# A change to a kernel

A Trainium2 kernel in raw Bass. Each change is traced through the code before it is run; then its result is given, and at the end why.

## The inputs

From the reference program:

~~~python
D_MODEL = 2048
BATCH = 1
SEQ = 256
DEPTH = 1
CHUNK = 64
HEAD_DIM = 128
N_HEADS_SB = 8
N_HEADS_CA = 8
W_SB = N_HEADS_SB * HEAD_DIM
W_CA = N_HEADS_CA * HEAD_DIM
LEFT_CHUNKS = 8
BAND = (LEFT_CHUNKS + 1) * CHUNK
REL_CLIP = 128
N_REL = REL_CLIP + CHUNK
Q_BLOCK = 128
D_FF = -(-8 * D_MODEL // (3 * 256)) * 256
D_PLE = 256
EPS = 1e-6
NEG = -1e30
IN_COLS = 3 * W_SB + 3 * W_CA + 2 * D_MODEL
DEPTH_2 = 2
N_MEM = 256
SC_WIDTH = 1024
SC_KERNEL = 3
SSD_HEADS = 32
SSD_HEAD_DIM = 64
SSD_WIDTH = SSD_HEADS * SSD_HEAD_DIM
SSD_STATE = 128
SSD_GROUPS = 4
SSD_CONV = 4
SSD_CHUNK = 128
SSD_CONV_DIM = SSD_WIDTH + 2 * SSD_GROUPS * SSD_STATE
DT_MIN = 0.001
DT_MAX = 0.1
MLA_HEADS = 16
MLA_Q_RANK = 768
MLA_KV_RANK = 512
MLA_NOPE = 128
MLA_ROPE = 64
MLA_V = 128
MLA_WIDTH = MLA_HEADS * MLA_V
ROPE_THETA = 10000.0
MEM_HEADS = 4
MEM_HEAD_DIM = 128
MEM_WIDTH = MEM_HEADS * MEM_HEAD_DIM
EVEN_IN = sum(EVEN_SPLITS)
EVEN_OUT = SC_WIDTH + SSD_WIDTH + MEM_WIDTH
def setup_inputs(seed=0):
    out = dict(first_inputs(seed))
    for name, value in second_inputs(seed + 1).items():
        if name != "x":
            out[name + "_2"] = value
    return out
def setup_inputs(seed=0):
    import zlib
    import numpy as np
    out = dict(_drawn_inputs(seed))
    spreads = {}
    factors = {'g_ple': 5.52,
     'mem_norm_w_2': 8.0,
     'ssd_conv_b_2': 6.653,
     'mem_k0_2': 3.869,
     'mem_v0_2': 3.078,
     'norm1_w_2': 6.241,
     'mla_q_norm_w_2': 8.0,
     'mla_kv_norm_w_2': 8.0,
     'mem_k1_2': 3.312}
    for name, (base, spread) in spreads.items():
        noise = np.random.default_rng([zlib.crc32(name.encode()), seed]).standard_normal(out[name].shape)
        drawn = base * np.exp(spread * noise) if base else spread * noise
        out[name] = __import__('jax').numpy.asarray(drawn.astype(out[name].dtype))
    for name, factor in factors.items():
        out[name] = (out[name] * factor).astype(out[name].dtype)
    return out
~~~

## The kernel

This version passes the check below. Parts that the changes do not touch are left out, as marked.

~~~python
from contextlib import ExitStack
import numpy as np
import concourse.bass as bass
from concourse import mybir
F32 = mybir.dt.float32
F32R = mybir.dt.float32r
I32 = mybir.dt.int32
ALU = mybir.AluOpType
ACT = mybir.ActivationFunctionType
AX = mybir.AxisListType
P = 128
TOK = 256
TH = TOK // P
D = 2048
NBW = 512
# ... lines 16 to 25 left out
EVW = 10272
# ... lines 27 to 55 left out
SQ = 32
# ... lines 57 to 77 left out
def program(nc, io, ctx):
# ... lines 79 to 82 left out
    def sem(name):
        return ctx.enter_context(nc.semaphore(name))
# ... lines 85 to 90 left out
    AT, WD = 48 * K, 80 * K
# ... lines 92 to 102 left out
    x3_t = pair("x3_t", 16, WD)
# ... lines 104 to 145 left out
    z_t = pair("z_t", 28, WD + 32 * K)
# ... lines 147 to 156 left out
     bm_t, cbm, zt, yb) = row_of(
# ... lines 158 to 166 left out
    dec, u_in, cv, xs, xdt, xde, st = row_of(
# ... lines 168 to 184 left out
    ybuf, = row_of(WD, ("ybuf", [P, TH, D], F32))
# ... lines 186 to 205 left out
    res, fin = row_of(WD + 60 * K, ("res", [P, 4, TH, NBW], F32), ("fin", [P, D], F32))
    acc = [ctx.enter_context(nc.psum_tensor(f"acc{n}", [P, NBW], F32)) for n in range(4)]
    turn = [ctx.enter_context(nc.psum_tensor(f"turn{n}", [P, NBW], F32)) for n in range(2)]
# ... lines 209 to 212 left out
    d_x = [dram(f"d_x{n}", (TOK, D)) for n in range(3)]
    d_h = dram("d_h", (TOK, NBW))
# ... lines 215 to 218 left out
    d_x4 = dram("d_x4", (TOK, D))
# ... lines 220 to 222 left out
    def halves(a):
        return a.rearrange("(t p) n -> p t n", p=P)
# ... lines 225 to 229 left out
    tile_ready = sem("tile_ready")
    tile_moved = [sem(f"tile_moved{s}") for s in range(2)]
    xin_landed = [sem(f"xin_landed{s}") for s in range(2)]
    H_MOVES = 16 + 4 * 16
    MEM_C = ((0, 1), (1, 2), (2, 4), (4, 6), (6, 8))
# ... lines 235 to 241 stand in the diff
    turn_hi = sem("turn_hi")
    turn_lo = sem("turn_lo")
    squared = sem("squared")
    sum_ready = sem("sum_ready")
    mean_ready = sem("mean_ready")
# ... lines 247 to 282 left out
    s_xs, s_cbm, s_xdt, s_xde, s_min = (sem(f"s_{n}") for n in ("xs", "cbm", "xdt", "xde", "min"))
    s_dec, s_st, s_state, s_m, s_xd, s_y = (sem(f"s_{n}") for n in ("dec", "st", "state", "m", "xd", "y"))
    s_ya, s_yb, s_zth, s_zs, s_yg, s_sq = (sem(f"s_{n}") for n in ("ya", "yb", "zth", "zs", "yg", "sq"))
    s_gm, s_gr, s_tile = (sem(f"s_{n}") for n in ("gm", "gr", "tile"))
# ... lines 287 to 297 left out
    TURN = {"mem": 0, "x": 4, "mix": 8, "ffn": 12, "ffo": 16, "ple": 27, "x3": 31,
            "sy": 35, "x4": 39, "oy": 43}
    STORED = {"mem": 0, "win": 2, "mix": 12, "ffo": 14, "gate": 16, "l2": 18,
              "sc": 24, "eout": 28, "omem": 30, "uq": 31, "ukv": 34, "oout": 38}
# ... lines 302 to 304 left out
    def natural(a):
        return a.rearrange("p (c b i) -> p c b i", c=4, i=SQ)
    def regrouped(a, on=True):
        return a.rearrange("p (b c i) -> p c b i", b=4, i=SQ) if on else natural(a)
# ... lines 309 to 341 left out
    def _(pool):
# ... lines 343 to 384 left out
        for n in range(4):
# ... lines 386 to 388 left out
            if n == 3:
                pool.wait_ge(turn_lo, 2 * TURN["mem"] + 2 + 2)
# ... lines 391 to 398 left out
        pool.dma_start(pl_row[:, :, :], halves(io["p"])).then_inc(late_in, 16)
# ... lines 400 to 414 left out
        def load_head(j, J, m):
# ... lines 416 to 422 left out
            pool.dma_start(v_h[j][:, :, :], halves(src)).then_inc(at_loaded[j], 16)
# ... lines 424 to 455 left out
        def load_blocks(dst, src, n):
            pool.wait_ge(turned, 2 * n)
            for b in range(P // SQ):
                pool.dma_start(dst[b * SQ:(b + 1) * SQ, :, :],
                               src[:, b * P:(b + 1) * P].rearrange("(a j) n -> j a n", j=SQ)).then_inc(blocks_in, 16)
        for n in range(BY_DVE["out"]):
            pool.wait_ge(tile_ready, n + 3)
            pool.dma_start(halves(d_h), tile[0][:, :, :]).then_inc(blocks_in, 16)
            pool.wait_ge(blocks_in, OUT_MOVES * n + 16)
# ... lines 465 to 481 left out
        for n in range(11):
            pool.wait_ge(sums_out, B0["ffn"] + 2 * n + 1 + 3)
            pool.dma_start(halves(d_h), tile[0][:, :, :]).then_inc(cols_in, 16)
            pool.wait_ge(cols_in, H_MOVES * n + 64 + 16)
            pool.wait_ge(turned, 2 * (TURN["ffo"] + n))
            for b in range(P // SQ):
                pool.dma_start(h_b[b * SQ:(b + 1) * SQ, :, :],
                               d_h[:, b * P:(b + 1) * P].rearrange("(a j) n -> j a n", j=SQ)).then_inc(cols_in, 16)
# ... lines 490 to 499 left out
        ev_v = halves(d_ev)
# ... lines 501 to 512 left out
        for b in range(2):
            store_block(ev_v, "ein", b, 0, At(b), b)
        all_stored(STORED["l2"] + 1)
        load_mem(0, 0, 0, d_ev)
        def ein_pair(i, last):
            store_block(ev_v, "ein", 2, i, At(2, i, 2), 0)
# ... lines 519 to 521 left out
            store_block(ev_v, "ein", 3, i, At(3, i, 2), 1)
# ... lines 523 to 545 left out
        all_stored(STORED["l2"] + 6)
        def load_short(j):
            for b in range(P // SQ):
                w = 6144 + 2048 * j + NBW * b
                pool.dma_start(sc_in[b * SQ:(b + 1) * SQ, :, :, :].rearrange("p a k n -> p a (k n)"),
# ... lines 551 to 556 stand in the diff
            store_block(ev_v, "sc", 2 * i, 0, At(12 + 2 * i), 0)
            if not last:
                pool.wait_ge(s_y, g.times(1))
                load_ac(g)
                pool.wait_ge(s_yg, g.times(1))
                load_z(g)
            if last:
                pool.wait_ge(s_y, 4)
                all_stored(STORED["sc"] + 2)
# ... lines 566 to 568 left out
            store_block(ev_v, "sc", 2 * i + 1, 0, At(13 + 2 * i), 1)
# ... lines 570 to 582 left out
        om_v = halves(d_om)
# ... lines 584 to 592 left out
        q_v, kv_v = halves(d_q), halves(d_kv)
# ... lines 594 to 658 left out
    def _(pe):
# ... lines 660 to 693 left out
        def turn_tile(n, src, ready, value):
            pe.wait_ge(ready, value)
            for h in range(2):
                pe.wait_ge(turn_lo, n.times(2, h + 1))
# ... lines 698 to 702 left out
                mm.then_inc(turned, 1)
        def source(turns, k):
            if k % 2 == 0:
                pe.wait_ge(turn_lo, 2 * (turns + k // 2) + 4)
# ... lines 707 to 710 left out
        pe.sem_inc(turned, 16)
# ... lines 712 to 714 left out
        for b in range(4):
            pe.wait_ge(sums_out, B0["mem"] + b + 1)
            for k in range(8):
                pe.wait_ge(turn_lo, 2 * TURN["mem"] + 2 + k + 1)
# ... lines 719 to 780 left out
        before = residual("mix", m_t, 8, TURN["mix"], TURN["ffn"], (sums_out, B0["mix"] + 3 + 3),
                          lambda: turn_tile(At(TURN["mix"] + 3), tile[0], tile_ready, 6))
# ... lines 783 to 793 left out
        before = residual("ffo", ff_t, 22, TURN["ffo"], TURN["ple"], (sums_out, B0["ffo"] + 3 + 3), None)
# ... lines 795 to 798 left out
        before = residual("gate", x_t, 8, TURN["ple"], TURN["x3"], (tile_ready, 4 + 3 + 3), before)
# ... lines 800 to 839 left out
        def pair_of(stage, b0, i, per, units, src, chunk, beside=None, turns=None, before=None):
            for b in range(2):
                n = blk(stage, b0 + b, i)
                pe.wait_ge(sums_out, n.times(1, 1))
                for k in range(units):
                    if before and (b, k) == (0, TURN_AT):
                        before()
                    if turns is not None:
                        source(turns, k)
                    if beside:
                        beside(units * b + k)
                    unit(At(U0[stage] + units * (b0 + b) + k, i, 2 * units), src, chunk + UCH * k, n.k % 2,
                         k == 0, k == units - 1)
        pair_of("ein", 0, 0, 0, 8, x3_t, 0, None, TURN["x3"], before)
        with pe.Fori(0, 4) as i:
            pair_of("ein", 2, i, 1, 8, x3_t, 0, lambda p: mem_job(0, At(0, i, 1), p - 6))
# ... lines 856 to 858 left out
        for c in range(16):
            w = slice(32 * c, 32 * c + P)
            x_hi, x_lo = (x3_t[x][:, c, :] for x in range(2))
# ... lines 862 to 882 left out
        pair_of("ez", 0, 0, 0, 8, x3_t, 0, time_steps)
        def ssd(p, g):
            n = At(g)
            if p == 7:
                pe.wait_ge(dt_v, 7)
                pe.wait_ge(s_yb, n.times(1, 1))
                pe.wait_ge(s_silu, n.times(1, 1))
                for t in range(TH):
                    for c in range(4):
                        mm = nc.tensor.transpose(turn[t][:, c * P:(c + 1) * P], cv[:, c, t * P:(t + 1) * P],
                                                 ident[:, :])
                mm.then_inc(s_xt, 1)
                nc.tensor.transpose(ps_s[:, 0:P], cv[:, 4, 0:P], ident[:, :])
                for t in range(TH):
                    w = slice(t * P, (t + 1) * P)
                    mm = nc.tensor.matmul(ps_s[:, (1 + t) * P:(2 + t) * P], cv[:, 4, w], cv[:, 5, w],
                                          start=True, stop=True)
                mm.then_inc(s_cb, 1)
            if p == 9:
                pe.wait_ge(s_xde, n.times(1, 1))
                nc.tensor.matmul(ps_s[:, :], bm_t[:, :], xde[:, :], start=True, stop=True).then_inc(s_st, 1)
            if p == 11:
                pe.wait_ge(s_m, n.times(1, 1))
                pe.wait_ge(s_xd, n.times(1, 1))
                pe.wait_ge(s_state, n.times(1, 1))
                for t in range(TH):
                    for h in range(HG):
                        w = slice(h * SP_, (h + 1) * SP_)
                        nc.tensor.matmul(turn[t][:, w], dec[:, t, h * P:(h + 1) * P], xdt[:, t, w],
                                         start=True, stop=True)
                pe.wait_ge(turn_lo, 2 * (TURN["sy"] + g) + 2)
# ... lines 914 to 920 stand in the diff
                        for t in range(TH):
                            at = (2 * h + c) * P
# ... lines 923 to 934 stand in the diff
            if k == 0:
                pe.wait_ge(sums_out, B0["eout"] + b + 1)
            turn_group(q, 3)
            if q == 6:
                pe.wait_ge(turn_lo, 2 * TURN["x4"] + 2)
# ... lines 940 to 942 left out
            unit(At(U0["eout"] + q), z_t, UCH * k, (B0["eout"] + b) % 2, k == 0, k == 13)
        for b in range(2, 4):
            pe.wait_ge(sums_out, B0["eout"] + b + 1)
            for k in range(14):
                unit(At(U0["eout"] + 14 * b + k), z_t, UCH * k, (B0["eout"] + b) % 2, k == 0, k == 13)
# ... lines 948 to 955 left out
        def latents(h):
# ... lines 957 to 959 left out
            for c in range(2):
                for t in range(TH):
                    at = (2 * h + c) * P
                    mm = nc.tensor.transpose(turn[h % 2][:, (c * TH + t) * P:(c * TH + t + 1) * P],
# ... lines 964 to 976 left out
        pair_of("omem", 0, 0, 0, 8, x_t, 0, omem_beside)
# ... lines 978 to 995 left out
        def latent_heads(p):
# ... lines 997 to 1034 left out
            for n in range(4):
                for h in range(2):
                    if p == GATED + 8 * n + 2 * h:
                        pe.wait_ge(l_tile, n + 1)
                        pe.wait_ge(turn_lo, 2 * (TURN["oy"] + n) + h + 2)
# ... lines 1040 to 1044 left out
                        mm.then_inc(turned, 1)
# ... lines 1046 to 1052 left out
        for b in range(4):
            n = B0["oout"] + b
            pe.wait_ge(sums_out, n + 1)
            for k in range(10 if b < 3 else 10 - SPLIT_T):
                if b == 0:
                    latent_heads(32 + k)
                    if k >= 2:
                        pe.wait_ge(turn_lo, 2 * TURN["oy"] + k - 1 + 2)
# ... lines 1061 to 1063 left out
    def _(act):
# ... lines 1065 to 1075 left out
        def high(n, dst, b, g=None):
            for h in range(2):
                act.wait_ge(turned, n.times(2, h + 1))
# ... lines 1079 to 1087 left out
        def high_blocks(n, src, dst, b, g=None):
            act.wait_ge(turned, 2 * (n + 1))
            if g is None:
                at = dst[0][:, 4 * b:4 * b + 4, :].rearrange("p c t -> p (c t)")
                last = nc.scalar.activation(at, src[:, :], ACT.Copy)
            else:
                for c in range(4):
                    last = nc.scalar.activation(dst[0][:, 4 * b + c, :], src[:, c * TOK:(c + 1) * TOK], ACT.Copy,
                                                scale=gain[:, g + 4 * b + c:g + 4 * b + c + 1])
            last.then_inc(turn_hi, 2)
# ... lines 1098 to 1205 left out
        def residual(stage, units, turns, dst, g, col, count, ready, before, gate=None):
# ... lines 1207 to 1238 left out
        before = residual("mix", 8, TURN["ffn"], x_t, 32, 16, 8, from_sums("mix"),
                          at_turn(lambda: high(At(TURN["mix"] + 3), m_t, At(3))))
        def high_ffn(n, i):
            act.wait_ge(turned, At(TURN["ffo"] + n, i, 1).times(2, 2))
# ... lines 1243 to 1260 left out
        before = residual("ffo", 22, TURN["ple"], x_t, 48, 24, 12, from_sums("ffo"),
                          lambda k: high_ffn(10, 0) if k == 8 else None)
# ... lines 1263 to 1278 left out
        before = residual("gate", 8, TURN["x3"], x3_t, 64, 40, 16, lambda b: (tile_ready, 4 + b + 3),
                          at_turn(before), ple_gate)
# ... lines 1281 to 1287 left out
        def mem_job(n, J, p, dst, chunk):
            _, qk_, pr_, pt_, y_, th_, sm_ = mbuf[n]
            qkv_ = mqkv[n][J.k % len(mqkv[n])]
            if p == 0:
                act.wait_ge(m_qk_ps, J.times(1, 1))
                nc.scalar.activation(qk_[:, :], turn[0][:, :], ACT.Copy).then_inc(m_qk, 1)
# ... lines 1294 to 1311 left out
        with act.Fori(0, 4) as i:
            for b in range(2):
                splits("ein", 8, 16 + 8 * b, i, 16,
                       lambda k: mem_job(0, At(0, i, 1), 8 * b + k - 6, z_t, At(16, i, 1).times(1)))
                scaled(At(U0["ein"] + 16 + 8 * b + 7, i, 16), b, b, At(STORED["l2"] + 1, i, 1).times(16, 16), scal)
# ... lines 1317 to 1346 left out
        def ssd(p, g):
            n, i, last_group = At(g), g, g == 3
            if p == 0:
                act.wait_ge(s_ut, n.times(1, 1))
                for c in range(6):
                    ch = At(c + 4 * g) if c < 4 else At(12 + 4 * (c - 3) + g)
                    last = nc.scalar.activation(cv[:, c, :], u_t[:, c, :], ACT.Identity,
                                                scale=col2[:, bass.ds(ch.times(1, 96), 1)],
                                                bias=col2[:, bass.ds(ch.times(1, 120), 1)])
                last.then_inc(s_tap, 1)
            if p == 3 and g:
                open_decays(n)
            if p == 4:
                act.wait_ge(s_conv, n.times(3, 3))
                nc.scalar.activation(th[:, :], cv[:, :, :].rearrange("p c t -> p (c t)"), ACT.Tanh)\
                    .then_inc(s_th, 1)
            if p == 5:
                act.wait_ge(s_z, n.times(16, 16))
                nc.scalar.activation(zth[:, :, :], zt[:, :, :], ACT.Tanh, scale=0.5).then_inc(s_zth, 1)
            if p == 7:
                act.wait_ge(s_xt, n.times(1, 1))
                for t in range(TH):
                    last = nc.scalar.activation(xs[:, t, :], turn[t][:, :], ACT.Copy)
                last.then_inc(s_xs, 1)
            if p == 9:
                act.wait_ge(s_st, n.times(1, 1))
                nc.scalar.activation(st[:, :], ps_s[:, :], ACT.Copy).then_inc(s_state, 1)
            if p == 12:
                act.wait_ge(s_yg, n.times(1, 1))
                for t in range(TH):
                    last = nc.scalar.activation(zth[:, t, :], yb[:, t, :], ACT.Square,
                                                accum_out=g_ss[:, t:t + 1])
                last.then_inc(s_sq, 1)
            if p in (14, 15) and not last_group:
# ... lines 1381 to 1387 stand in the diff
                        last = nc.scalar.activation(z_t[0][:, ch, :], ps_y[:, c * TOK:(c + 1) * TOK], ACT.Copy,
                                                    scale=gain[:, 96 + ch:97 + ch])
# ... lines 1390 to 1397 stand in the diff
                scaled(At(U0["sc"] + 16 * g + 8 * b + 7), b, b, 16 * (STORED["sc"] + g + 1), scal)
        def short(k, j):
            if k == 7 * j + 5:
                act.wait_ge(c_u, j + 1)
                nc.scalar.activation(sc_in[:, :, 2, :], sc_in[:, :, 3, :], ACT.Tanh, scale=0.5).then_inc(c_th, 1)
            if k == 7 * j + 11:
                act.wait_ge(c_y, j + 1)
                nc.scalar.activation(z_t[0][:, 20 + 4 * j:24 + 4 * j, :].rearrange("p c t -> p (c t)"),
# ... lines 1406 to 1409 left out
        def eout_beside(b, k):
            if k == TURN_AT:
                eout_tile(b - 1)
            if (b, k - 1) in X4_AT:
                n = X4_AT[b, k - 1]
                high_blocks(TURN["x4"] + n, r_t, x_t, n, 80)
# ... lines 1416 to 1418 left out
        for q in range(28):
            high_group(q, 3)
# ... lines 1421 to 1450 left out
        def omem_beside(p):
            if p in (2, 4, 6, 8, 10):
                h = p // 2 - 1
                act.wait_ge(lat_ps, h + 1)
                for c in range(2):
                    last = nc.scalar.activation(lat_t[0][:, 2 * h + c, :], turn[h % 2][:, c * TOK:(c + 1) * TOK],
# ... lines 1457 to 1481 left out
        def latent_heads(p):
            if p == 0:
                mem_job(1, At(7), 7, o_t, 19)
            for J in range(16):
                s, q = J % 2, p - 2 * J
                if q == 0:
                    if J % 2 == 0:
                        act.wait_ge(l_qr_ps, J // 2 + 1)
                        nc.scalar.activation(lr[J // 2 % 2][:, :], turn[1][:, 0:TOK], ACT.Copy).then_inc(l_qr, 1)
# ... lines 1491 to 1497 left out
            for n in range(4):
                for h in range(2):
                    if p == GATED + 8 * n + 2 * h:
                        act.wait_ge(turned, 2 * (TURN["oy"] + n) + h + 1)
# ... lines 1502 to 1526 left out
        for t in range(TH):
# ... lines 1528 to 1536 left out
            for b in range(2, 4):
                act.wait_ge(fin_act, 2 * t + b - 1)
                act.dma_start(halves(io["out"])[:, t, b * NBW:(b + 1) * NBW], res[:, b, t, :]).then_inc(act_moved, 16)
    @block.vector
    def _(dve):
# ... lines 1542 to 1553 left out
        def low(n, dst, b, g=None):
            for h in range(2):
# ... lines 1556 to 1570 left out
                last.then_inc(turn_lo, 1)
        def turn_blocks(n, count, src, dst):
            dve.wait_ge(blocks_in, count)
            dve.wait_ge(turn_lo, 2 * n + 2)
            nc.vector.transpose(dst[:, :].rearrange("p (c a i) -> p c a i", c=4, i=SQ),
                                src[:, :, :].rearrange("p a (c i) -> p c a i", c=4)).then_inc(turned, 2)
        def low_blocks(n, src, dst, b, g=None):
            dve.wait_ge(turn_hi, 2 * (n + 1))
            if g is None:
                w = slice(4 * b, 4 * b + 4)
                last = nc.vector.tensor_tensor(dst[1][:, w, :].rearrange("p c t -> p (c t)"), src[:, :],
                                               dst[0][:, w, :].rearrange("p c t -> p (c t)").bitcast(F32),
                                               ALU.subtract)
            else:
                for c in range(4):
                    last = nc.vector.scalar_tensor_tensor(
                        out=dst[1][:, 4 * b + c, :], in0=src[:, c * TOK:(c + 1) * TOK],
                        scalar=gain[:, g + 4 * b + c:g + 4 * b + c + 1],
                        in1=dst[0][:, 4 * b + c, :].bitcast(F32), op0=ALU.mult, op1=ALU.subtract)
            last.then_inc(turn_lo, 2)
        def mean_squares(r, col, count):
            dve.wait_ge(squared, count)
            nc.vector.tensor_reduce(total[:, 2 * r:2 * r + 2],
                                    stat[:, col:col + 8].rearrange("p (t b) -> p t b", t=TH),
                                    AX.X, ALU.add).then_inc(sum_ready, 1)
            dve.wait_ge(sum_ready, r + 1)
        def norm(r, col, count):
            mean_squares(r, col, count)
            nc.vector.tensor_scalar(mean[:, 2 * r:2 * r + 2], total[:, 2 * r:2 * r + 2], 1.0 / D, EPS,
                                    ALU.mult, ALU.add).then_inc(mean_ready, 1)
# ... lines 1601 to 1603 left out
        dve.sem_inc(turn_lo, 2)
# ... lines 1605 to 1611 left out
        dve.sem_inc(s_yb, 1)
# ... lines 1613 to 1616 left out
        def low_cols(dst, src, chunk, g, n):
# ... lines 1618 to 1622 left out
            last.then_inc(turn_lo, 1)
# ... lines 1624 to 1651 left out
        def attend(p, i):
            for j in range(4):
# ... lines 1654 to 1660 left out
                if p == HEAD_AT_UNIT[j] + 1:
# ... lines 1662 to 1666 left out
                    nc.vector.scalar_tensor_tensor(out=z[kind][:, :], in0=ps_s[:, 0:H3], scalar=SCALE,
                                                   in1=more, op0=ALU.mult, op1=ALU.add).then_inc(at_z, 1)
# ... lines 1669 to 1674 left out
                if p == HEAD_AT_UNIT[j] + 2 and kind == "sb":
# ... lines 1676 to 1682 left out
                    nc.vector.tensor_tensor_scan(left[:, H3 - 1:P - 1:-1], ones[:, :],
                                                 drop[:, H3 - 1:P - 1:-1], 0.0,
                                                 ALU.mult, ALU.add).then_inc(at_scan, 1)
# ... lines 1686 to 1696 left out
                if p == HEAD_AT_UNIT[j] + 5:
                    dve.wait_ge(at_pt_ps, J.times(1, 1))
                    nc.vector.tensor_copy(p_t[s][:, :], turn[1][:, 0:H3]).then_inc(at_pt, 1)
# ... lines 1700 to 1713 left out
        for n in range(4):
# ... lines 1715 to 1729 left out
            dve.wait_ge(turned, 2 * (TURN["mix"] + n))
# ... lines 1731 to 1738 left out
        def residual(stage, units, turns, dst, g, add, before, norm_of=None):
# ... lines 1740 to 1758 left out
        def add_to(stage, units):
            def add(b):
# ... lines 1761 to 1772 left out
        before = residual("mix", 8, TURN["ffn"], x_t, 32, add_to("mix", 8),
                          at_turn(lambda: low(At(TURN["mix"] + 3), m_t, At(3))))
# ... lines 1775 to 1794 left out
        def next_ffn(p, n, i):
            if p == 6:
                dve.wait_ge(cols_in, At(n, i, 1).times(H_MOVES, 64 + H_MOVES))
                nc.vector.transpose(h_t[:, :].rearrange("p (c a i) -> p c a i", c=4, i=SQ),
                                    h_b[:, :, :].rearrange("p a (c i) -> p c a i", c=4)).then_inc(turned, 2)
            if p == 9:
                dve.wait_ge(turn_hi, At(TURN["ffo"] + n, i, 1).times(2, 2))
                w = bass.ds(At(n, i, 1).times(4), 4)
                nc.vector.tensor_tensor(ff_t[1][:, w, :].rearrange("p c t -> p (c t)"), h_t[:, :],
                                        ff_t[0][:, w, :].rearrange("p c t -> p (c t)").bitcast(F32),
                                        ALU.subtract).then_inc(turn_lo, 2)
# ... lines 1806 to 1809 left out
        before = residual("ffo", 22, TURN["ple"], x_t, 48, add_to("ffo", 22), lambda k: next_ffn(k, 10, 0))
# ... lines 1811 to 1832 left out
        before = residual("gate", 8, TURN["x3"], x3_t, 64, ple_add, at_turn(before), (3, 24, 16))
        def mem_job(n, J, p, dst, chunk):
# ... lines 1835 to 1848 left out
            if p == 4:
                dve.wait_ge(m_pt_ps, J.times(1, 1))
                nc.vector.tensor_copy(pt_[:, :], turn[1][:, :]).then_inc(m_pt, 1)
# ... lines 1852 to 1890 left out
        def time_steps(p):
# ... lines 1892 to 1894 left out
            if p == 2:
                dve.wait_ge(pe_once, 2)
                dve.wait_ge(cc, 3)
                for t in range(TH):
                    w = slice(32 * t, 32 * t + 32)
                    last = nc.vector.scalar_tensor_tensor(out=dtz[:, w], in0=ps_y[:, TOK + 32 * t:TOK + 32 * t + 32],
                                                          scalar=scal[:, t:t + 1],
                                                          in1=rowb[:, 0:32], op0=ALU.mult, op1=ALU.add)
                last.then_inc(dt_v, 1)
            if p == 4:
                dve.wait_ge(act_once, 7)
                nc.vector.scalar_tensor_tensor(out=dts[:, :], in0=dtz[:, :], scalar=0.0, in1=dts[:, :],
                                               op0=ALU.max, op1=ALU.add).then_inc(dt_v, 1)
# ... lines 1908 to 1936 left out
        def ssd(p, g):
            n = At(g)
            if p in (0, 1, 2):
# ... lines 1940 to 1944 left out
                for c in range(6):
# ... lines 1946 to 1948 left out
                    last = nc.vector.scalar_tensor_tensor(out=cv[:, c, back:], in0=u, scalar=w,
                                                          in1=cv[:, c, back:], op0=ALU.mult, op1=ALU.add)
                last.then_inc(s_conv, 1)
            if p == 5:
                dve.wait_ge(s_th, n.times(1, 1))
                c_ = cv[:, :, :].rearrange("p c t -> p (c t)")
                nc.vector.scalar_tensor_tensor(out=c_, in0=th[:, :], scalar=1.0, in1=c_,
                                               op0=ALU.add, op1=ALU.mult).then_inc(s_silu, 1)
            if p == 6:
                dve.wait_ge(s_zth, n.times(1, 1))
                nc.vector.scalar_tensor_tensor(out=zt[:, :, :], in0=zth[:, :, :], scalar=1.0, in1=zt[:, :, :],
                                               op0=ALU.add, op1=ALU.mult).then_inc(s_zs, 1)
            if p == 7:
                dve.wait_ge(s_cb, n.times(1, 1))
                nc.vector.tensor_copy(bm_t[:, :], ps_s[:, 0:P])
                for t in range(TH):
                    last = nc.vector.tensor_tensor(cbm[:, t, :], ps_s[:, (1 + t) * P:(2 + t) * P], tri[:, :],
                                                   ALU.mult)
# ... lines 1967 to 1972 stand in the diff
                                                   xs[:, t, :].rearrange("p (h d) -> p h d", h=HG),
                                                   per_head(a, SP_), ALU.mult)
                last.then_inc(s_xdt, 1)
                dve.wait_ge(s_xdt, n.times(1, 1))
                nc.vector.tensor_tensor(xde[:, :].rearrange("p (h d) -> p h d", h=HG),
                                        xdt[:, 0, :].rearrange("p (h d) -> p h d", h=HG),
                                        per_head(d_end[:, bass.ds(n.times(HG), HG)], SP_), ALU.mult)\
                    .then_inc(s_xde, 1)
            if p == 9:
# ... lines 1982 to 1987 left out
                for t in range(TH):
                    x_ = xs[:, t, :].rearrange("p (h d) -> p h d", h=HG)
                    last = nc.vector.tensor_tensor(x_, x_, per_head(rowb[:, bass.ds(n.times(HG, 64), HG)], SP_),
                                                   ALU.mult)
                last.then_inc(s_xd, 1)
# ... lines 1993 to 2006 stand in the diff
                nc.vector.scalar_tensor_tensor(out=yb[:, :, :], in0=yb[:, :, :], scalar=0.5, in1=zt[:, :, :],
                                               op0=ALU.mult, op1=ALU.mult).then_inc(s_yg, 1)
            if p == 13:
                dve.wait_ge(s_sq, n.times(1, 1))
                nc.vector.tensor_scalar(g_ms[:, :], g_ss[:, :], 1.0 / NBW, EPS, ALU.mult, ALU.add)\
                    .then_inc(s_gm, 1)
            if p == 14:
                dve.wait_ge(s_gr, n.times(1, 1))
                for t in range(TH):
                    last = nc.vector.tensor_scalar(yb[:, t, :], yb[:, t, :], g_r[:, t:t + 1], None, ALU.mult)
# ... lines 2017 to 2023 stand in the diff
                        last = nc.vector.scalar_tensor_tensor(
                            out=z_t[1][:, ch, :], in0=ps_y[:, c * TOK:(c + 1) * TOK], scalar=gain[:, 96 + ch:97 + ch],
                            in1=z_t[0][:, ch, :].bitcast(F32), op0=ALU.mult, op1=ALU.subtract)
# ... lines 2027 to 2034 stand in the diff
            splits("sc", 16, 16 * g, 0, 0, lambda k: sc_beside(k, g))
        def short(k, j):
            if k == 7 * j + 4:
                dve.wait_ge(c_in, 64 * (j + 1))
                nc.vector.tensor_tensor(sc_in[:, :, 1, :], sc_in[:, :, 1, :], sc_in[:, :, 2, :], ALU.mult)\
                    .then_inc(c_u, 1)
            if k == 7 * j + 6:
                dve.wait_ge(c_th, j + 1)
                nc.vector.scalar_tensor_tensor(out=sc_in[:, :, 3, :], in0=sc_in[:, :, 2, :], scalar=1.0,
                                               in1=sc_in[:, :, 3, :], op0=ALU.add, op1=ALU.mult)\
# ... lines 2045 to 2049 left out
            if k == 7 * j + 8:
# ... lines 2051 to 2056 left out
                for tap in (2, 1, 0):
# ... lines 2058 to 2060 left out
                    for c in range(4):
# ... lines 2062 to 2065 left out
                        else:
                            last = nc.vector.scalar_tensor_tensor(
                                out=sc_cv[:, c, back:], in0=u, scalar=w, in1=sc_cv[:, c, back:],
                                op0=ALU.mult, op1=ALU.add)
# ... lines 2070 to 2074 left out
            if k == 7 * j + 11:
                dve.wait_ge(c_hi, j + 1)
                w = slice(20 + 4 * j, 24 + 4 * j)
                nc.vector.tensor_tensor(z_t[1][:, w, :].rearrange("p c t -> p (c t)"), sc_y[:, :],
                                        z_t[0][:, w, :].rearrange("p c t -> p (c t)").bitcast(F32),
                                        ALU.subtract).then_inc(c_lo, 1)
        def eout_add(b):
# ... lines 2082 to 2084 left out
            for t in range(TH):
                last = nc.vector.scalar_tensor_tensor(out=tile[b % 2][:, t, :], in0=xin[b % 2][:, t, :],
                                                      scalar=rstd[:, 8 + t:9 + t], in1=acc[2 * bank + t][:, :],
                                                      op0=ALU.mult, op1=ALU.add)
            last.then_inc(sums_out, 1)
        def eout_beside(b, k):
# ... lines 2091 to 2093 left out
            if (b, k - 2) in X4_AT:
                n = X4_AT[b, k - 2]
                low_blocks(TURN["x4"] + n, r_t, x_t, n, 80)
        for q, (b, k) in enumerate(EOUT_ORDER):
            low_group(q, 3)
# ... lines 2099 to 2108 left out
        def tables(k):
# ... lines 2110 to 2142 left out
            if k == 4:
                dve.wait_ge(r_step, 9)
                nc.vector.scalar_tensor_tensor(out=ang3[:, :, :], in0=ang3[:, :, :], scalar=PI / 2,
                                               in1=ang[:, :, :], op0=ALU.add, op1=ALU.add).then_inc(r_step, 1)
# ... lines 2147 to 2160 left out
        nc.vector.tensor_tensor(kr_pad[:, :, 64:P], kr[:, :, :], ang2[:, :, :], ALU.add).then_inc(r_kr, 1)
        nc.vector.tensor_scalar(scal[:, :], rstd[:, 12:14], 0.5, None, ALU.mult).then_inc(cc, 1)
        dve.wait_ge(act_once, 11)
        for m, width in enumerate((768, 512)):
            nc.vector.tensor_scalar(mean[:, 16 + 2 * m:18 + 2 * m], stat[:, 56 + 2 * m:58 + 2 * m],
                                    1.0 / width, EPS, ALU.mult, ALU.add).then_inc(lat_ms, 1)
# ... lines 2167 to 2187 left out
        def rotate(j):
# ... lines 2189 to 2199 left out
            nc.vector.tensor_tensor(q_, q_, swap, ALU.add).then_inc(l_rot, 1)
# ... lines 2201 to 2208 left out
        def latent_heads(p):
            if p == 0:
                mem_job(1, At(7), 7, o_t, 19)
            for J in range(16):
                s, q = J % 2, p - 2 * J
                sums = lsm[:, 8 * s:8 * s + 8]
                if q == 1:
                    dve.wait_ge(l_scores, J + 1)
                    nc.vector.scalar_tensor_tensor(out=lz[s][:, :], in0=ps_s[:, 0:H3], scalar=L_SCALE,
                                                   in1=causal[:, :], op0=ALU.mult, op1=ALU.add).then_inc(l_z, 1)
# ... lines 2219 to 2225 left out
                if q == 3:
                    dve.wait_ge(l_pt_ps, J + 1)
                    nc.vector.tensor_copy(lpt[s][:, :], turn[1][:, 0:H3]).then_inc(l_pt, 1)
# ... lines 2229 to 2239 left out
            for n in range(4):
# ... lines 2241 to 2246 left out
                for h in range(2):
                    if p == GATED + 8 * n + 2 * h:
                        dve.wait_ge(turn_hi, 2 * (TURN["oy"] + n) + h + 1)
                        w = slice(4 * n + 2 * h, 4 * n + 2 * h + 2)
                        nc.vector.tensor_tensor(o_t[1][:, w, :].rearrange("p c t -> p (c t)"), turn[0][:, :],
                                                o_t[0][:, w, :].rearrange("p c t -> p (c t)").bitcast(F32),
                                                ALU.subtract).then_inc(turn_lo, 1)
        dve.wait_ge(mask_ready, 7)
        for n in range(4):
            splits("zc", 8, 8 * n, 0, 0, lambda k: latent_heads(8 * n + k))
            dve.wait_ge(sums_out, B0["zc"] + n + 3)
            nc.vector.scalar_tensor_tensor(out=tile[n % 2][:, :, :], in0=zgt[:, :, :], scalar=1.0,
                                           in1=tile[n % 2][:, :, :], op0=ALU.add, op1=ALU.mult).then_inc(l_zs, 1)
# ... lines 2260 to 2272 left out
        def oout_add(b, t):
            bank = (B0["oout"] + b) % 2
            return nc.vector.tensor_tensor(natural(res[:, b, t, :]), natural(acc[2 * bank + t][:, :]),
                                           regrouped(xin[b % 2][:, t, :], b < BY_DVE["eout"]), ALU.add)
# ... lines 2277 to 2284 left out
        for t in range(TH):
# ... lines 2286 to 2288 left out
            nc.vector.tensor_reduce(total[:, 14 + t:15 + t], stat[:, 4 * t:4 * t + 4], AX.X, ALU.add)\
                .then_inc(sum_ready, 1)
            dve.wait_ge(sum_ready, 8 + t)
            nc.vector.tensor_scalar(mean[:, 14 + t:15 + t], total[:, 14 + t:15 + t], 1.0 / D, EPS,
                                    ALU.mult, ALU.add).then_inc(mean_ready, 1)
# ... lines 2294 to 2300 left out
def tiles_of(w, width=NBW):
    k, n = w.shape
    w = w.reshape(k // (UCH * P), UCH, P, n // width, width).transpose(3, 0, 2, 1, 4)
    return w.reshape(-1, P, UCH * width)
def pairs_of(w):
    return w.reshape(len(w), 8, 2, P // SQ, SQ).transpose(0, 1, 3, 2, 4).reshape(len(w), -1)
def regroup(w):
    return w.reshape(len(w), -1, 4, 4, SQ).transpose(0, 1, 3, 2, 4).reshape(len(w), -1)
def kernel(**inputs):
    import numpy as np
    import concourse.bacc as bacc
    from concourse.bass_utils import run_bass_kernel_spmd as run
    a = {k: np.asarray(v) for k, v in inputs.items()}
    mem = np.concatenate([a[n] for n in ("mem_k0_2", "mem_v0_2", "mem_k1_2", "mem_v1_2")], axis=1)
    ffn = a["w_ffn_in"][0].reshape(D, 2, 11, 4, 4, SQ).transpose(0, 2, 1, 4, 3, 5).reshape(D, -1)
    sb, ca = (tiles_of(a[n][0]).reshape(4, 4, P, UW) for n in ("w_sb_out", "w_ca_out"))
# ... lines 2317 to 2323 stand in the diff
    split = BY_DVE["eout"] * NBW
    out0 = tiles_of(np.concatenate([regroup(out0[:, :split]), out0[:, split:]], axis=1))
    first = [14 * b + k for b, k in EOUT_ORDER]
    w1 = a["w_in1_2"]
    uq = a["mla_w_uq_2"].reshape(768, 16, 192)
    uq = np.concatenate([pairs_of(uq[:, :, :P]), uq[:, :, P:].reshape(768, -1)], axis=1)
    ukv = a["mla_w_ukv_2"].reshape(512, 16, 2, P)
    ukv = np.stack([pairs_of(ukv[:, :, 0]).reshape(512, 4, NBW), ukv[:, :, 1].reshape(512, 4, NBW)], axis=2)
    out1 = np.concatenate([a["w_out1_2"][D:], a["w_out1_2"][:D]])
    win = a["w_in"][0]
    qkv = win[:, :6144].reshape(D, 2, 3, 8, 4, SQ)
    qk = qkv[:, :, :2].transpose(0, 1, 3, 4, 2, 5).reshape(D, 2, -1)
    win = np.concatenate([np.concatenate([qk, qkv[:, :, 2].reshape(D, 2, -1)], axis=2).reshape(D, -1), win[:, 6144:]],
                         axis=1)
    units = [tiles_of(mem), tiles_of(win),
             np.stack([sb, ca], axis=1).reshape(-1, P, UW),
             tiles_of(a["w_mix_out"][0]), tiles_of(ffn), tiles_of(a["w_ffn_out"][0]),
             tiles_of(a["w_ple_in"][0]), tiles_of(a["w_ple_gate"][0]),
             tiles_of(ein[:, :10 * NBW]), dt, tiles_of(ein[:, 10 * NBW:]), tiles_of(short), out0[first], out0[28:],
             tiles_of(w1[:, :3 * OLW], OLW), tiles_of(w1[:, 3392:]), tiles_of(uq),
             tiles_of(ukv.reshape(512, -1)), tiles_of(w1[:, 3 * OLW:3392]), tiles_of(out1)]
    stream = np.concatenate([np.pad(u, ((0, 0), (0, 0), (0, UW - u.shape[2]))) for u in units])
    gains = np.concatenate([a[n].reshape(-1, P) for n in (
        "mem_norm_w_2", "g_mix", "g_ffn", "g_ple", "norm0_w_2", "norm1_w_2", "ssd_norm_w_2",
        "mla_q_norm_w_2", "mla_kv_norm_w_2")])
    arrays = {
        "stream": stream, "gain_cols": gains.T, "x": a["x"][0], "mem": a["mem_2"][0], "p": a["p"][0, 0],
        "mem_cols": a["mem_2"][0].T.reshape(16, P, TOK).transpose(1, 0, 2),
        "x_cols": a["x"][0].T.reshape(16, P, TOK).transpose(1, 0, 2),
        "rel_bias": a["rel_bias"][0], "g_final": a["g_final"], "final_norm": a["final_norm_w_2"],
        "conv_cols": np.concatenate([a[n].reshape(-1, P) for n in (
            "sc_conv_w_2", "ssd_conv_w_2", "ssd_conv_b_2")]).T,
        "rowb": np.concatenate([a[n] for n in ("ssd_dt_bias_2", "ssd_a_log_2", "ssd_d_2")]),
        "inv": (10000.0 ** (-np.arange(32) / 32)).astype(np.float32), "positions": a["positions_2"].reshape(TH, P).T,
    }
    arrays = {k: np.ascontiguousarray(v) for k, v in arrays.items()}
# ... lines 2360 to 2362 left out
    io["out"] = nc.dram_tensor("out", (TOK, D), F32, kind="ExternalOutput").ap()
    build(nc, io)
    r = run(nc, [arrays], core_ids=[0])
    return r.results[0]["out"].reshape(1, TOK, D)
~~~

## The check

Each version is built for the chip and then run in the instruction-level simulator with its race detector on. The run must end, and the outputs must be finite and agree with the reference within bounds. A version can fail by a data race, a semaphore race, a deadlock, NaN or inf, wrong values, a read of memory that it has not written, or a refusal by the build. The simulator fills memory that was never written with NaN and refuses most reads of bytes that still belong to an earlier tile.

## Change 1, to the kernel above

~~~diff
--- before.py
+++ after.py
@@ -235,7 +235,7 @@
     mem_in = [sem(f"mem_in{n}") for n in range(3)]
     cols_in = sem("cols_in")
     act_moved = sem("act_moved")
-    blocks_in = sem("blocks_in")
+    blocks_in, groups_in = sem("blocks_in"), sem("groups_in")
     OUT_MOVES, RES_MOVES = 16 + 4 * 16, 4 * 16
     BLOCKS = {"out": 0, "mix": 0, "ffo": 3, "gate": 7, "eout": 10}
     turned = sem("turned")
@@ -551,6 +551,13 @@
                                d_ev[:, w:w + NBW].rearrange("(a j) n -> j a n", j=SQ)).then_inc(c_in, 16)
         def sc_pair(i, last):
             g = At(1 + i)
+            if i:
+                pool.wait_ge(s_tile, i)
+                pool.dma_start(halves(d_h), yb[:, :, :]).then_inc(groups_in, 16)
+                pool.wait_ge(groups_in, OUT_MOVES * (i - 1) + 16)
+                for b in range(P // SQ):
+                    pool.dma_start(yb[b * SQ:(b + 1) * SQ, :, :].rearrange("p t (a n) -> p (t a) n", n=P),
+                                   d_h[:, b * P:(b + 1) * P].rearrange("(a j) n -> j a n", j=SQ)).then_inc(groups_in, 16)
             if not last:
                 pool.wait_ge(s_silu, g.times(1))
                 load_u(g)
@@ -914,7 +921,7 @@
                 nc.tensor.matmul(ps_y[:, :], cv[:, 5, P:TOK], st[:, :], start=True, stop=True).then_inc(s_y, 1)
         def turn_group(p, n):
             for h in range(2):
-                if p == (3 if n < 3 else 1) + 3 * h:
+                if p == 1 + 3 * h:
                     pe.wait_ge(s_tile, n + 1)
                     pe.wait_ge(turn_lo, 2 * (TURN["sy"] + n) + h + 2)
                     for c in range(2):
@@ -923,12 +930,8 @@
                             mm = nc.tensor.transpose(ps_y[:, (c * TH + t) * P:(c * TH + t + 1) * P],
                                                      yb[:, t, at:at + P], ident[:, :])
                     mm.then_inc(turned, 1)
-        def sc_beside(p, g):
-            ssd(p, g)
-            if g:
-                turn_group(p, g - 1)
         for g in range(4):
-            pair_of("sc", 2 * g, 0, 0, 8, x3_t, 0, lambda p: sc_beside(p, g))
+            pair_of("sc", 2 * g, 0, 0, 8, x3_t, 0, lambda p: ssd(p, g))
         def turn_x4(b):
             turn_tile(At(TURN["x4"] + b), tile[b % 2], sums_out, B0["eout"] + b + 3)
         for q, (b, k) in enumerate(EOUT_ORDER):
@@ -1381,7 +1384,7 @@
                 decays(n + 1, p - 14)
         def high_group(p, n):
             for h in range(2):
-                if p == (3 if n < 3 else 1) + 3 * h + 1:
+                if p == 1 + 3 * h + 1:
                     act.wait_ge(turned, 2 * (TURN["sy"] + n) + h + 1)
                     for c in range(2):
                         ch = 4 * n + 2 * h + c
@@ -1390,8 +1393,8 @@
                     last.then_inc(turn_hi, 1)
         def sc_beside(p, g):
             ssd(p, g)
-            if g:
-                high_group(p, g - 1)
+            if g and p == 6:
+                high_blocks(TURN["sy"] + g - 1, xdt[:, :, :].rearrange("p t n -> p (t n)"), z_t, g - 1, 96)
         for g in range(4):
             for b in range(2):
                 splits("sc", 8, 16 * g + 8 * b, 0, 0, lambda k: sc_beside(8 * b + k, g))
@@ -1967,6 +1970,7 @@
                 last.then_inc(s_cbm, 1)
             if p == 8:
                 dve.wait_ge(s_xs, n.times(1, 1))
+                dve.wait_ge(turn_lo, 2 * (TURN["sy"] + g) + 2)
                 for t in range(TH):
                     a = dts[:, bass.ds(32 * t + HG * g, HG)]
                     last = nc.vector.tensor_tensor(xdt[:, t, :].rearrange("p (h d) -> p h d", h=HG),
@@ -1993,14 +1997,18 @@
             if p == 11:
                 dve.wait_ge(s_y, n.times(1, 1))
                 dve.wait_ge(s_xd, n.times(1, 1))
-                for t in range(TH):
-                    nc.vector.tensor_tensor(yb[:, t, :], turn[t][:, :], xs[:, t, :], ALU.add)
+                if g:
+                    dve.wait_ge(turned, 2 * (TURN["sy"] + g))
+                for t in range(TH):
+                    nc.vector.tensor_tensor(regrouped(yb[:, t, :], g < 3), natural(turn[t][:, :]),
+                                            natural(xs[:, t, :]), ALU.add)
                 nc.vector.tensor_tensor(xdt[:, 1, :].rearrange("p (h d) -> p h d", h=HG),
                                         ps_y[:, :].rearrange("p (h d) -> p h d", h=HG),
                                         per_head(e_ac[:, bass.ds(n.times(HG), HG)], SP_), ALU.mult)\
                     .then_inc(s_ya, 1)
                 dve.wait_ge(s_ya, n.times(1, 1))
-                nc.vector.tensor_tensor(yb[:, 1, :], yb[:, 1, :], xdt[:, 1, :], ALU.add).then_inc(s_yb, 1)
+                nc.vector.tensor_tensor(regrouped(yb[:, 1, :], g < 3), regrouped(yb[:, 1, :], g < 3),
+                                        natural(xdt[:, 1, :]), ALU.add).then_inc(s_yb, 1)
             if p == 12:
                 dve.wait_ge(s_zs, n.times(1, 1))
                 dve.wait_ge(s_yb, n.times(1, 2))
@@ -2017,7 +2025,7 @@
                 last.then_inc(s_tile, 1)
         def low_group(p, n):
             for h in range(2):
-                if p == (3 if n < 3 else 1) + 3 * h + 1:
+                if p == 1 + 3 * h + 1:
                     dve.wait_ge(turn_hi, 2 * (TURN["sy"] + n) + h + 1)
                     for c in range(2):
                         ch = 4 * n + 2 * h + c
@@ -2027,8 +2035,14 @@
                     last.then_inc(turn_lo, 1)
         def sc_beside(p, g):
             ssd(p, g)
-            if g:
-                low_group(p, g - 1)
+            if g and p == 5:
+                n = TURN["sy"] + g - 1
+                dve.wait_ge(groups_in, OUT_MOVES * g)
+                dve.wait_ge(turn_lo, 2 * n + 2)
+                nc.vector.transpose(xdt[:, :, :].rearrange("p t (c a i) -> p (t c) a i", c=2, i=SQ),
+                                    yb[:, :, :].rearrange("p t (a c i) -> p c (t a) i", a=4, i=SQ)).then_inc(turned, 2)
+            if g and p == 7:
+                low_blocks(TURN["sy"] + g - 1, xdt[:, :, :].rearrange("p t n -> p (t n)"), z_t, g - 1, 96)
             if p == 15 and g < 3:
                 turn_u(g + 1)
         for g in range(4):
@@ -2317,7 +2331,8 @@
     w0 = a["w_in0_2"]
     xbc = np.concatenate([w0[:, 6144:8192].reshape(D, 4, 4, 4, SQ)] + [
         w0[:, at:at + 512].reshape(D, 4, 1, 4, SQ) for at in (8192, 8704)], axis=2).transpose(0, 1, 3, 2, 4)
-    ein = np.concatenate([w0[:, 9248:EVW], xbc.reshape(D, -1), w0[:, 4096:6144]], axis=1)
+    ein = np.concatenate([w0[:, 9248:EVW], xbc.reshape(D, -1), regroup(w0[:, 4096:5632]),
+                          w0[:, 5632:6144]], axis=1)
     dt = w0[:, 9216:9248].reshape(16, P, 32).transpose(1, 0, 2).reshape(1, P, -1)
     short = w0[:, :4096].reshape(D, 4, 2, 4, 4, SQ).transpose(0, 2, 4, 1, 3, 5).reshape(D, -1)
     out0 = np.concatenate([a["w_out0_2"][1024:], a["w_out0_2"][:1024]])
~~~

### Trace

1. The hunks, in order:
 - Semaphores: `groups_in` is added.
 - Pool `sc_pair`: for i = 1..3, `yb` is stored to `d_h` and comes back in four partition-block loads into `yb`.
 - PE: `turn_group` is fixed to p = 1, 4 and no longer runs in "sc"; it stays for n = 3.
 - ACT: `high_group` gets the same positions; "sc" gets `high_blocks` at p = 6 from `xdt` into `z_t`, gain 96.
 - DVE p = 8: a new wait on `turn_lo`.
 - DVE p = 11: a wait on `turned`, and `yb` written in regrouped columns for g < 3.
 - DVE `low_group` and `sc_beside`: a 32x32 transpose `yb` to `xdt` at p = 5, `low_blocks` at p = 7.
 - Host: z columns 4096:5632 regrouped.

2. Column order. `regrouped` is "p (b c i) -> p c b i", so logical column 128c+32b+i sits at 128b+32c+i. At p = 11 the output is regrouped, while `turn[t]`, `xs` and `xdt[:, 1]` are read natural, so each logical column meets its own. The second add reads and writes `yb` regrouped. At p = 12 `yb` meets `zt` with no rearrangement, so `zt` must be regrouped for groups 0..2. The z columns 4096:6144 are four groups of 512; 4096:5632 is exactly three, and `regroup` sends (c,b,i) to (b,c,i). Group 3 is natural on both sides (`g < 3` false, 5632:6144 untouched). The square sum and the `g_r` scale do not depend on column order.

3. The round trip. `d_h` is (256, 512); `halves(d_h)` is [128, 2, 512], the shape `yb[:, :, :]` needs. Load b takes columns 128b..128b+127 with token = 32A+j, A = 0..7, into partition 32b+j, row A of "(t a)" (2 x 4 rows of 128). So `yb[32b+j, A, 32c+i]` holds token 32A+j, logical column 128c+32b+i. The transpose source "p c (t a) i" walks c, A, i; the destination "p (t c) a i" with c = 2 has a = 8 and position 256C+32A+i, C = 0..3. Swapping within 32x32 blocks gives partition 32b+i, position 256c+32A+j: channel on partition, token along the row. `high_blocks` reads `src[:, c*TOK:(c+1)*TOK]`, TOK = 256, the same order. It writes `z_t[0][:, 4(g-1)+c]` with gain 96+4(g-1)+c, which equals the old `96 + ch`.

4. Do the merged views exist as strides? In `yb`, t steps 512 and a steps 128 with count 4, so (t a) is one step of 128. In `xdt`, t steps 512 and c steps 256 with count 2, so (t c) is one step of 256. Each view has three free dims, as `turn_blocks` has.

5. `turned`, `turn_hi`, `turn_lo` counts. Turn n ends with `turned` at 2n+2, `turn_lo` at 2n+4 because of `dve.sem_inc(turn_lo, 2)`. For g = 1, n = 35: the DVE waits `turn_lo` >= 72, transposes, and `turned` becomes 72. ACT waits 2(n+1) = 72 and adds 2 to `turn_hi`; DVE waits `turn_hi` 72, then `turn_lo` becomes 74. For g = 2, n = 36 waits 74. For g = 3, n = 37 ends with `turn_lo` 78. Then the PE does turn 38, waiting `turn_lo` 2*38+2 = 78 for h = 0. The new DVE wait at p = 8 is 72 for g = 0, met by turn 34 of x3; 74 for g = 1, met by `low_blocks` at p = 7, earlier on the same queue. At p = 11 with g = 1, `turned` >= 72 is the transpose of p = 5.

6. `groups_in`. For i = 1: store brings 16, wait is 80*0+16; four loads bring 80; DVE waits 80*1. For i = 2: wait 96, then 160. For i = 3: wait 176, then 240. Could late loads of i = 1 satisfy or confuse the i = 2 wait? Pool first waits `s_tile` 2, which DVE raises at p = 14 of g = 1, after its wait for 80. So no increment is outstanding. The same chain orders the i = 2 store into `d_h` behind the i = 1 loads out of it.

7. `yb` lifetime. Store i follows `s_tile` i, which follows `s_gr` and `s_sq`, so ACT's Square has read it. Loads overwrite `yb` only after the store has landed (full 16 increment; the Trainium skill says only the full count means the data landed, and queue order alone does not). DVE transposes after all four loads, and p = 11 rewrites `yb` after `turned` shows that read complete. The PE no longer reads `yb` before group 3.

8. `xdt` lifetime. Before p = 5 of group g its last readers are the PE matmuls of g-1 (p = 11; `s_y` was waited by DVE, on a later matmul, and matmuls complete in order) and the DVE add that raised `s_yb`, waited at p = 12. After the transpose, ACT reads under `turned`, and DVE reads after `turn_hi`, itself after ACT's wait. The p = 8 overwrite waits for `turn_lo`, which closes both reads, ACT's through `turn_hi`.

9. Is `xdt` a rounded type, losing the low half? Its declaration is left out. Existing DVE reads, such as `xdt[:, 0, :]` for `xde`, have no `.bitcast(F32)`, unlike every printed DVE read of `z_t[0]`, which points to plain F32.

10. Deadlock. Pool at i = 1 waits `s_tile` 1, raised at p = 14 of g = 0, which needs nothing from i = 1. The preceding `store_block` 1 needs the end of group 0, which needs splits DVE finishes before group 1. DVE at p = 5 of g = 1 raises `s_silu` in `ssd` before waiting `groups_in`; Pool issues the loads before its `s_silu` wait. `load_u` for group 1, which `turn_u` at p = 15 of g = 0 needs, is issued at i = 0, before any new wait. ACT p = 6 waits DVE p = 5, which needs ACT p = 4 and the loads behind `groups_in`. PE p = 11 waits `turn_lo` from DVE p = 7. No cycle.

11. Removed waits. The PE's `s_tile` and `turn_lo` waits in `turn_group` for n < 3 go with its reads of `yb` and writes of `ps_y`. `ps_y` is still guarded by the wait before its matmul at p = 11. Does eout see z chunks 0..11 complete? The PE's wait of 2*(35+3)+2 = 78 in group 3 covers turn 37.

12. PSUM and operands. The p = 11 adds have one PSUM input and one SBUF input. The new transpose is SBUF to SBUF, with no bank use. `d_h` last served the ffn blocks, which the ffo turns consumed.

13. Weighing: no fault was found. The riskiest access is the in-place reload of `yb`, closed by the `groups_in` wait of 80(i-1)+16 before it and `turned` at p = 11 after it. What remains is the left-out declarations of `xdt` and `yb`, and the builder's handling of the merged views. The forecast is a pass.

Verdict before the run: it passes the check (chance of passing: 88 in 100).

### Result

The version passed the check.

## Why change 1 passed

A near version failed with a data race:

~~~text
RaceCondition: Single-core race (core 0)
WRITE(xdt_153) without proper synchronization with prior op READ(xdt_153) which is DVE instruction #1154, but this WRITE is only synchronized with DVE instructions through #1147.
[cut]
~~~

From that version to this one:

~~~diff
--- before.py
+++ after.py
@@ -1971,4 +1971,5 @@
             if p == 8:
                 dve.wait_ge(s_xs, n.times(1, 1))
+                dve.wait_ge(turn_lo, 2 * (TURN["sy"] + g) + 2)
                 for t in range(TH):
                     a = dts[:, bass.ds(32 * t + HG * g, HG)]
~~~

The tightest place is `xdt` in groups 1 to 3. At p = 7 the new `low_blocks` call reads it in four `scalar_tensor_tensor` instructions, and only the last carries `then_inc(turn_lo, 2)`. At p = 8 `ssd` overwrites both halves of `xdt`.

The passing version puts `dve.wait_ge(turn_lo, 2 * (TURN["sy"] + g) + 2)` between them. For g = 1 that asks for 74, which only the `low_blocks` increment of turn 35 reaches (72 + 2). ACT's earlier read in `high_blocks` is already ordered, because `low_blocks` first waits on `turn_hi`.

The near version lacks just that line. Its message reports a write to `xdt_153` against a read by DVE instruction #1154, ordered only through #1147. The read is likely one of the `low_blocks` instructions and the write likely the p = 8 multiply; the message does not name the writer's line.

So the rule comes from the message: the checker wants proper synchronization, a wait or an explicit drain, even between a read and a later write on the same Vector queue. The Trainium skill calls that queue strict FIFO and shows the hazard for a read after a write; it does not settle this opposite order on the chip (not run).

The trace in hindsight. The forecast was right. Step 8 decided it: the p = 8 overwrite "waits for `turn_lo`, which closes both reads"; the near version confirms that the line is needed. Step 13 ranked the `yb` reload as riskiest, while the near version failed on `xdt`.

Step 12 is false in part: "The p = 11 adds have one PSUM input and one SBUF input". That holds for the two adds over `turn[t]`; the last add reads `yb` and `xdt[:, 1, :]`, both SBUF, which is legal. Two smaller slips change nothing in the verdict. Step 1 gives `high_group` "the same positions" as `turn_group`, but `p == 1 + 3 * h + 1` puts it at p = 2 and 5, one after the PE's 1 and 4. Step 4's "Each view has three free dims" holds for the two views of the transpose; the load's view of `yb`, "p (t a) n", has two.

The recounted values 72, 74, 78 and 16, 80, 96, 160, 176, 240 hold. Step 9 on the type of `xdt`, step 10 on `store_block` and step 12 on `d_h` rested on left-out lines; the pass shows that none of them broke the check, not what those lines say.

To carry over. When a change reuses a buffer as scratch, check that the next overwrite is ordered behind the scratch's last reader by a wait or an explicit drain, even when reader and writer are both Vector instructions, since this checker does not accept queue order there.
